# A change to a kernel

A Trainium2 kernel in raw Bass. Each change is traced through the code before it is run; then its result is given, and at the end why.

## The inputs

From the reference program:

~~~python
D_MODEL = 1024
BATCH = 1
SEQ = 1024
DEPTH = 1
BRANCH_WIDTH = D_MODEL // 2
HEAD_DIM = 64
N_BRANCH = 4
CONV_WIDTH_A = BRANCH_WIDTH
CONV_K = 3
NSA_HEADS = BRANCH_WIDTH // HEAD_DIM
NSA_KV_GROUPS = 2
NSA_REP = NSA_HEADS // NSA_KV_GROUPS
NSA_WIDTH = NSA_HEADS * HEAD_DIM
KV_WIDTH = NSA_KV_GROUPS * HEAD_DIM
CMP_BLOCK = 32
CMP_STRIDE = 16
SLC_BLOCK = 64
SLC_TOPN = 16
WIN = 512
Q_BLOCK = 128
NEG = -1e30
FORCE = 1e6
POOL_WINDOWS = (2, 4, 8, 16)
POOL_GROUPS = len(POOL_WINDOWS)
POOL_GROUP_DIM = BRANCH_WIDTH // POOL_GROUPS
POOL_WIDTH = BRANCH_WIDTH
SGU_CHUNK = 128
SGU_GROUPS = 4
SGU_WIDTH = BRANCH_WIDTH
SGU_GROUP_DIM = SGU_WIDTH // SGU_GROUPS
D_FF = 2816
FF_CONV_K = 3
RMS_EPS = 1e-6
IN_SPLITS = (CONV_WIDTH_A, CONV_WIDTH_A, CONV_WIDTH_A, NSA_WIDTH, 6 * KV_WIDTH, 3 * NSA_HEADS,
             POOL_WIDTH, 2 * SGU_WIDTH, N_BRANCH * D_MODEL)
N_IN = sum(IN_SPLITS)
kernel_name = 'hybrid_gated_parallel_mixer'
_drawn_inputs = setup_inputs
def setup_inputs(seed: int = 0) -> dict:
    key = jax.random.key(seed)
    k = jax.random.split(key, 20)
    f32 = jnp.float32
    nrm = lambda kk, shape: jax.random.normal(kk, shape, f32)
    L = DEPTH
    return {
        'x': nrm(k[0], (BATCH, SEQ, D_MODEL)),
        'norm1_g': 1.0 + 0.1 * nrm(k[1], (L, D_MODEL)),
        'w_in': nrm(k[2], (L, D_MODEL, N_IN)) * D_MODEL ** -0.5,
        'conv_a_w': nrm(k[3], (L, CONV_K, CONV_WIDTH_A)) * CONV_K ** -0.5,
        'qk_norm_g': 1.0 + 0.1 * nrm(k[4], (L, 4, HEAD_DIM)),
        'cmp_pe': 0.5 * nrm(k[5], (L, 2, CMP_BLOCK, HEAD_DIM)),
        'cmp_w1': nrm(k[6], (L, 2, CMP_BLOCK * HEAD_DIM, HEAD_DIM)) * (CMP_BLOCK * HEAD_DIM) ** -0.5,
        'cmp_w2': nrm(k[7], (L, 2, HEAD_DIM, HEAD_DIM)) * HEAD_DIM ** -0.5,
        'pool_w': nrm(k[8], (L, POOL_GROUPS, POOL_GROUP_DIM, POOL_GROUP_DIM)) * POOL_GROUP_DIM ** -0.5,
        'pool_scale': 1.0 + 0.1 * nrm(k[9], (L, POOL_WIDTH)),
        'sgu_norm_g': 1.0 + 0.1 * nrm(k[10], (L, SGU_WIDTH)),
        'sgu_w': nrm(k[11], (L, SGU_GROUPS, SGU_CHUNK, SGU_CHUNK)) * SGU_CHUNK ** -0.5,
        'sgu_b': 1.0 + 0.1 * nrm(k[12], (L, SGU_GROUPS, SGU_CHUNK)),
        'w_branch': nrm(k[13], (L, N_BRANCH, BRANCH_WIDTH, D_MODEL)) * BRANCH_WIDTH ** -0.5,
        'w_o': nrm(k[14], (L, D_MODEL, D_MODEL)) * D_MODEL ** -0.5,
        'norm2_g': 1.0 + 0.1 * nrm(k[15], (L, D_MODEL)),
        'w_up': nrm(k[16], (L, D_MODEL, 2 * D_FF)) * D_MODEL ** -0.5,
        'conv_ff_w': nrm(k[17], (L, FF_CONV_K, D_FF)) * FF_CONV_K ** -0.5,
        'w_down': nrm(k[18], (L, D_FF, D_MODEL)) * D_FF ** -0.5,
    }
def setup_inputs(seed=0):
    import zlib
    import numpy as np
    out = dict(_drawn_inputs(seed))
    spreads = {}
    factors = {'qk_norm_g': 8.0, 'sgu_norm_g': 2.76}
    for name, (base, spread) in spreads.items():
        noise = np.random.default_rng([zlib.crc32(name.encode()), seed]).standard_normal(out[name].shape)
        drawn = base * np.exp(spread * noise) if base else spread * noise
        out[name] = __import__('jax').numpy.asarray(drawn.astype(out[name].dtype))
    for name, factor in factors.items():
        out[name] = (out[name] * factor).astype(out[name].dtype)
    return out
~~~

## The kernel

This version passes the check below. Parts that the changes do not touch are left out, as marked.

~~~python
from contextlib import ExitStack
import numpy as np
import concourse.bass as bass
from concourse import mybir
ALU = mybir.AluOpType
ACT = mybir.ActivationFunctionType
F32 = mybir.dt.float32
F32R = mybir.dt.float32r
BF16 = mybir.dt.bfloat16
AX = mybir.AxisListType.X
P = 128
S = 1024
DM = 1024
BW = 512
# ... lines 15 to 17 left out
CMP_STRIDE = 16
CMP_BLOCK = 32
WIN = 512
D_FF = 2816
# ... lines 22 to 24 left out
TT = S // P
KT = DM // P
BK = BW // P
FT = D_FF // P
HALF = 512
NCMP = (S - CMP_BLOCK) // CMP_STRIDE + 1
CW = NCMP + 1
L16 = CMP_BLOCK // 2
KV = GROUPS * HD
COL_Q = 3 * BW
COL_KV = COL_Q + BW
# ... lines 36 to 46 left out
CHAIN_TURN = 8 * TT + 11 + 2 * 3 * TT + 1
C_CA = 0
# ... lines 49 to 56 stand in the diff
    def enter(self, i, per_turn):
        self.base, self.at, self.per_turn = i * per_turn, self.n, per_turn
    def leave(self, turns):
        assert self.n - self.at == self.per_turn, (self.n - self.at, self.per_turn)
        self.n, self.base = self.at + turns * self.per_turn, 0
# ... lines 62 to 64 left out
    def wait(self):
        self.eng.wait_ge(self.sem, self.base + self.n)
    def link(self, ins):
# ... lines 68 to 74 stand in the diff
    if n > 0:
        eng.wait_ge(semaphore, base + n)
TILE_ORDER = list(range(TT - 1, -1, -1))
COMPRESS = (3, 6, 10)
def attention_tasks():
    tasks = []
    for i in TILE_ORDER:
        first = max(0, i - WIN // P)
# ... lines 83 to 103 left out
    slots, at = [], 0
    for u in range(len(units) + LAG + 4):
        slot = dict(n=u, pieces=[], unit=None, values=None, turn=None, sum=None, final=None, evacuate=None)
# ... lines 107 to 115 left out
        for n, last in enumerate(last_unit):
# ... lines 117 to 127 left out
def build(nc, x, norm1_g, w_in, conv_a_w, qk_norm_g, cmp_pe, cmp_w1, cmp_w2, pool_w, pool_scale,
# ... lines 129 to 133 left out
    for slot in slots:
# ... lines 135 to 139 left out
    with ExitStack() as ctx:
        def place(name, at_kb, shape, dt):
            return nc.alloc_sbuf_tensor_at(name, shape, dt, offset=SBUF_BASE + int(at_kb * KB))
        def sem(name):
            return ctx.enter_context(nc.semaphore(name))
        actT_h = place("actT_h", 0, [P, KT, S], F32R)
        actT_l = place("actT_l", 32, [P, KT, S], F32R)
# ... lines 147 to 151 left out
        raw = place("raw", 96, [P, 2, 1024], F32)
# ... lines 153 to 199 left out
        sgu_g = place("sgu_g", 160, [P, BW], F32)
        sgu_bias = place("sgu_bias", 162, [P, BK, P], F32)
        sgu_w32 = place("sgu_w32", 164, [P, BK, P], F32)
# ... lines 203 to 208 left out
        wo_h = place("wo_h", 160, [P, KT, DM], F32R)
        wo_l0 = place("wo_l0", 192, [P, 2, DM], F32R)
        wo_l2 = place("wo_l2", 64, [P, KT - 2, DM], F32R)
        x2a = place("x2a", 202.5, [P, 4, TT], F32)
# ... lines 213 to 225 stand in the diff
            t = place(name, cur[0], shape, dt)
# ... lines 227 to 235 left out
        chan = small("chan", [P, CHAN])
# ... lines 237 to 258 left out
        bank = ctx.enter_context(nc.psum_tensor("bank", [P, 8, HALF], F32))
        flat = bank[:, :, :].rearrange("p b n -> p (b n)")
# ... lines 261 to 271 left out
        xT_done = sem("xT_done")
        norm_loaded = sem("norm_loaded")
        xh_done = sem("xh_done")
        xl_done = sem("xl_done")
# ... lines 276 to 316 left out
        pl_done = sem("pl_done")
        mm_done = sem("mm_done")
        freed = sem("freed")
# ... lines 320 to 323 left out
        obl_done = sem("obl_done")
# ... lines 325 to 335 left out
        sguc_loaded = sem("sguc_loaded")
# ... lines 337 to 349 left out
        mgh_done = sem("mgh_done")
# ... lines 351 to 364 stand in the diff
        passed = sem("passed")
# ... lines 366 to 381 left out
        def turned_tile(first_bank, t):
# ... lines 383 to 388 stand in the diff
            sp.dma_start(x_in[:, 0, :], x[0, 0:P, :]).then_inc(x_loaded[0], 16)
            sp.dma_start(norm1_b[:, :], norm1_g[0].partition_broadcast(P)).then_inc(norm_loaded, 16)
            for t in range(1, TT):
                sp.dma_start(x_in[:, t, :], x[0, t * P:(t + 1) * P, :]).then_inc(x_loaded[t], 16)
            for at, src, n in ((C_CA, conv_a_w[0].rearrange("j c -> (j c)"), 3 * BK),
                               (C_CF, conv_ff_w[0].rearrange("j c -> (j c)"), 3 * FT), (C_PS, pool_scale[0], BK)):
                sp.dma_start(chan_rows[at:at + n, :], src.rearrange("(k p) -> k p", p=P)).then_inc(const_loaded, 16)
# ... lines 396 to 401 left out
            for g in range(GROUPS):
# ... lines 403 to 405 left out
                for c in SPLIT_ORDER:
# ... lines 407 to 409 left out
                    elif c < 6:
                        if g and c == 2:
                            sp.wait_ge(qkT_done, g * TT)
                        for k in range(2):
                            kt = 2 * (c - 2) + k
                            cols = w_in[0, kt * P:(kt + 1) * P, COL_KV:COL_KV + 6 * KV].rearrange("p (j n) -> p j n", n=KV)
# ... lines 416 to 428 left out
            def load(m, slot, dst, src):
                sp.wait_ge(pl_done, m + 1)
                sp.sem_inc(passed, 1)
                sp.dma_start(dst, src).then_inc(piece_loaded[slot], 16)
            def ring_piece(slot, k=KT):
                return raw[:, slot, 0:k * P].rearrange("p (k n) -> p k n", k=k)
# ... lines 435 to 441 left out
            def sp_value(v):
                return v if isinstance(v, int) else sp.snap(v)
            with sp.Fori(0, KT // 2) as t:
                load_merge(1, t, PIECE["merge1"])
            for c in range(3 * BK):
                col = (BW, 2 * BW, 0)[c % 3] + (c // 3) * P
# ... lines 448 to 453 left out
            for c in range(BK):
                if c == 1:
                    sp.wait_ge(v_mm, TT)
                    sp.dma_start(pool_w32[:, :, :], pool_w[0].rearrange("g c d -> c g d")).then_inc(poolw_loaded, 16)
# ... lines 458 to 463 stand in the diff
                load_merge(3, t, PIECE["merge3"])
            for c in range(KT):
                load(PIECE["wo"] + c, c % 2, raw[:, c % 2, :], w_o[0, c * P:(c + 1) * P, :])
            sp.wait_ge(mgl_done, 1)
            sp.dma_start(norm2_b[:, :], norm2_g[0].partition_broadcast(P)).then_inc(norm_loaded, 16)
# ... lines 469 to 486 stand in the diff
        def _(pool):
# ... lines 488 to 494 left out
            nc.gpsimd.affine_select(out=ident[:, :], in_=ident[:, :], compare_op=ALU.not_equal, fill=1.0,
                                    base=0, pattern=[[-1, P]], channel_multiplier=1).then_inc(consts_made, 1)
            nc.gpsimd.affine_select(out=tri[:, :], in_=tri[:, :], compare_op=ALU.is_ge, fill=NEG,
                                    base=0, pattern=[[-1, P]], channel_multiplier=1).then_inc(consts_made, 1)
            nc.gpsimd.affine_select(out=wstart[:, :], in_=wstart[:, :], compare_op=ALU.is_gt, fill=NEG,
                                    base=0, pattern=[[1, P]], channel_multiplier=-1).then_inc(consts_made, 1)
            nc.gpsimd.affine_select(out=cmask[:, :, :], in_=cmask[:, :, :], compare_op=ALU.is_ge, fill=NEG,
                                    base=1 - CMP_BLOCK, pattern=[[P, TT], [-CMP_STRIDE, CW]],
                                    channel_multiplier=1).then_inc(consts_made, 1)
            nc.gpsimd.affine_select(out=any31[:, :], in_=any31[:, :], compare_op=ALU.is_ge, fill=0.0,
                                    base=1 - CMP_BLOCK, pattern=[[0, 1]], channel_multiplier=1).then_inc(consts_made, 1)
            pool.wait_ge(consts_made, 11)
            nc.gpsimd.tensor_copy(identb[:, :], ident[:, :]).then_inc(consts_made, 1)
            with pool.Fori(0, GROUPS) as g:
# ... lines 509 to 516 left out
                for slot in slots:
# ... lines 518 to 528 left out
                    if slot["sum"] is not None:
# ... lines 530 to 532 left out
                        nc.gpsimd.tensor_tensor(o[0], o[0], o[1], ALU.add).then_inc(pool_chain, 1)
                        pool.wait_ge(pool_chain, g * TT + i + 1)
                        nc.gpsimd.tensor_tensor(o[0], o[0], o[2], ALU.add).then_inc(summed, 1)
                pool.wait_ge(ol_done, g * TT + TT)
# ... lines 537 to 550 stand in the diff
                act.wait_ge(x_loaded[t], 16)
                if t:
# ... lines 553 to 650 left out
            def high_ring(turn, per, m, c, slot):
                act.wait_ge(piece_loaded[slot], turn * (per // 2 * 16) + (m // 2 * 16 + 16))
                act.wait_ge(mm_done, turn * per + (c + 1))
                nc.scalar.activation(ring_h[:, slot, :], raw[:, slot, :], ACT.Copy).then_inc(ph_done, 1)
# ... lines 655 to 742 left out
            with act.Fori(0, KT // 2 - 1) as t:
                merge(3, t, PIECE["merge3"], CHUNK["merge3"], 3 * KT)
            merge(3, KT // 2 - 1, PIECE["merge3"], CHUNK["merge3"], 3 * KT, last=True)
            act.wait_ge(mm_done, 2 + CHUNK["ff"] - 1)
            for k in range(KT):
# ... lines 748 to 754 stand in the diff
                    act.wait_ge(sq_done, TT + t)
                nc.scalar.activation(squares2[:, :], x2[:, t, :], ACT.Square, accum_out=ssq[:, t:t + 1]).then_inc(sq_done, 1)
            def root(t0, t1, count):
                act.wait_ge(xa_done, TT + count)
                nc.scalar.activation(x2a[:, 1, t0:t1], x2a[:, 0, t0:t1], ACT.Sqrt).then_inc(xr_done, 1)
# ... lines 760 to 762 left out
            for t in range(TT):
                if t < 4:
                    sum_of_squares(4 + t)
                act.wait_ge(xT_done, TT + t + 1)
# ... lines 767 to 794 stand in the diff
            def inverse_root(a, root, y, t, n, root_done, count):
                dve.wait_ge(root_done, count)
                ch.link(nc.vector.reciprocal(y, root))
                ch.link(nc.vector.tensor_tensor(t, y, y, ALU.mult))
                ch.link(nc.vector.tensor_tensor(t, t, a, ALU.mult))
                ch.link(nc.vector.tensor_scalar(t, t, -0.5, 1.5, ALU.mult, ALU.add))
# ... lines 801 to 807 stand in the diff
            ch.link(nc.vector.tensor_copy(vc_h[:, 0:HD], zc[0:CW, 0:HD]))
            ch.link(nc.vector.tensor_copy(vc_l[:, :], zc[0:CW, 0:HD + 1]))
            ch.link(nc.vector.tensor_scalar(vc_h[:, HD:HD + 1], zc[0:CW, 0:1], 1.0, None, ALU.add))
# ... lines 811 to 960 left out
            def low_ring(turn, m, slot):
                low(turn, 4, m, ring_l[:, slot, :], raw[:, slot, :], ring_h[:, slot, :])
# ... lines 963 to 981 left out
            def own(semaphore, value):
                dve.wait_ge(semaphore, value)
# ... lines 984 to 1104 left out
            def merged_low(k):
                own(acc_done, 2 + 3 * KT + k + 1)
                dve.wait_ge(mgh_done, k + 1)
                nc.vector.tensor_tensor(actT_l[:, k, :], merged[:, k, :], actT_h[:, k, :].bitcast(F32),
                        ALU.subtract).then_inc(mgl_done, 1)
                low(0, 4, PIECE["wo"] + k, wo_low(k), raw[:, k % 2, :], wo_h[:, k, :])
            def first_merged():
                merged_low(0)
                merged_low(1)
# ... lines 1114 to 1120 stand in the diff
                nc.vector.scalar_tensor_tensor(xn2[:, t % 2, :], x2[:, t, :], x2a[:, 2, t:t + 1], norm2_b[:, :],
                                               ALU.mult, ALU.mult).then_inc(xn_done, 1)
            def residual(t):
                dve.wait_ge(x_loaded[t], 32)
                dve.wait_ge(wo_mm, t + 1)
                b = 2 * (t % 4) if t < 4 else 2 * (t % 2)
                nc.vector.tensor_tensor(x2[:, t, :], x2[:, t, :], flat[:, b * HALF:(b + 2) * HALF],
                        ALU.add).then_inc(x2_done, 1)
# ... lines 1129 to 1140 left out
            for t in range(TT):
# ... lines 1142 to 1144 left out
                cols = slice(t * P, (t + 1) * P)
                nc.vector.tensor_tensor(actT_l[:, :, cols], turned_tile(4, t), actT_h[:, :, cols].bitcast(F32),
                                        ALU.subtract).then_inc(xl_done, 1)
                if t + 2 < TT:
# ... lines 1149 to 1198 stand in the diff
            for t in range(TT):
# ... lines 1200 to 1378 left out
            def chunk(turn, m, c, slot, k_tiles, ah, al, tile, normed_tiles=False):
                pe.wait_ge(pl_done, turn * 4 + (2 + m + 1))
                pe.wait_ge(freed, turn * 4 + (c + 1))
                product(k_tiles, lambda k: ring_h[:, slot, k * P:(k + 1) * P], lambda k: ring_l[:, slot, k * P:(k + 1) * P],
                        ah, al, 2 * tile, normed_tiles).then_inc(mm_done, 1)
# ... lines 1384 to 1474 left out
            def turn_normed(t):
                pe.wait_ge(xn_done, TT + t + 1)
                if t < 2:
                    pe.wait_ge(x2_done, t + 3)
                else:
                    pe.wait_ge(xl_done, TT + t - 1)
                for k in range(KT):
                    ins = nc.tensor.transpose(bank[:, 4 + 2 * (t % 2) + k // 4, (k % 4) * P:(k % 4 + 1) * P],
                                              xn2[:, t % 2, k * P:(k + 1) * P], ident[:, :])
                ins.then_inc(xT_done, 1)
            for t in range(TT - 3):
                if t < 4:
                    pe.wait_ge(x2_done, t + 1 if t < 2 else t + 3)
# ... lines 1488 to 1528 stand in the diff
        arrays[f"in_{name}"] = a
        args.append(nc.dram_tensor(f"in_{name}", a.shape, mybir.dt.from_np(a.dtype), kind="ExternalInput").ap())
    args.append(nc.dram_tensor("out_0", (1, S, DM), F32, kind="ExternalOutput").ap())
    build(nc, *args)
    return run(nc, [arrays], core_ids=[0]).results[0]["out_0"]
~~~

## The check

Each version is built for the chip and then run in the instruction-level simulator with its race detector on. The run must end, and the outputs must be finite and agree with the reference within bounds. A version can fail by a data race, a semaphore race, a deadlock, NaN or inf, wrong values, a read of memory that it has not written, or a refusal by the build. The simulator fills memory that was never written with NaN and refuses most reads of bytes that still belong to an earlier tile.

## Change 1, to the kernel above

~~~diff
--- before.py
+++ after.py
@@ -49,8 +49,13 @@
 C_CF = C_CA + 3 * BK
 C_PS = C_CF + 3 * FT
 CHAN = C_PS + BK
+DMA_SCRATCH = 2048
 SBUF_BASE = 16512
+SBUF_LOW = (DMA_SCRATCH - 16384) / 1024
 KB = 1024
+DIRECT = 2
+SEVENS = FT - DIRECT
+NB = 4
 class Chain:
     def __init__(self, eng, sem):
         self.eng, self.sem, self.n, self.base, self.at = eng, sem, 0, 0, 0
@@ -68,7 +73,7 @@
         self.mark(ins)
         self.wait()
 STAGES = (("merge1", 16, 16), ("conv", 12, 12), ("merge0", 16, 16), ("v", 4, 0), ("pool", 4, 4), ("merge2", 16, 16),
-          ("u", 4, 4), ("merge3", 16, 16), ("wo", 8, 0), ("ff", 2 * FT, 2 * FT))
+          ("u", 4, 4), ("merge3", 16, 16), ("wo", 8, 0), ("ff", 0, 0))
 PIECE = {name: sum(n for _, n, _ in STAGES[:i]) for i, (name, _, _) in enumerate(STAGES)}
 CHUNK = {name: sum(n for _, _, n in STAGES[:i]) for i, (name, _, _) in enumerate(STAGES)}
 def after(eng, semaphore, base, n):
@@ -213,13 +218,20 @@
         xn2 = place("xn2", 88, [P, 2, DM], F32)
         norm2_b = place("norm2_b", 152, [P, DM], F32)
         squares2 = place("squares2", 156, [P, DM], F32)
-        wd_raw = place("wd_raw", 64, [P, 2, DM], F32)
-        wd_h = place("wd_h", 72, [P, 2, DM], F32R)
-        wd_l = place("wd_l", 80, [P, 2, DM], F32R)
-        ffc = place("ffc", 88, [P, 2, S], F32)
-        ffa_h = place("ffa_h", 152, [P, 2, S], F32R)
-        ffa_l = place("ffa_l", 160, [P, 2, S], F32R)
-        ffg = place("ffg", 168, [P, 2, S + 2], F32)
+        block_h = place("block_h", 104, [P, NB, HALF], F32R)
+        block_l = place("block_l", 112, [P, NB, HALF], F32R)
+        ffc = place("ffc", 64, [P, S], F32)
+        ffa_h = place("ffa_h", 68, [P, S], F32R)
+        ffa_l = place("ffa_l", 72, [P, S], F32R)
+        wd_raw = place("wd_raw", 84, [P, DM], F32)
+        wd_h = place("wd_h", 88, [P, DM], F32R)
+        wd_l = place("wd_l", 92, [P, DM], F32R)
+        ffd = place("ffd", 200, [P, HALF], F32)
+        side = [place(f"side{i}", -6 + 2 * i, [P, HALF], F32) for i in range(3)]
+        t1_h, t1_l, t2_h, t2_l, t3_h, t3_l, t4_h, t4_l = (
+            place(name, at, [P, 4, HALF], F32R) for name, at in (
+                ("t1_h", SBUF_LOW), ("t1_l", 76), ("t2_h", 152), ("t2_l", 160), ("t3_h", 168), ("t3_l", 176),
+                ("t4_h", 184), ("t4_l", 192)))
         cur = [202.75]
         def small(name, shape, dt=F32):
             n = int(np.prod(shape[1:])) * (2 if dt == BF16 else 4)
@@ -351,14 +363,29 @@
         mgl_done = sem("mgl_done")
         wo_mm = sem("wo_mm")
         x2_done = sem("x2_done")
-        gcopy_done = sem("gcopy_done")
-        ffc_done = sem("ffc_done")
+        fw_loaded = sem("fw_loaded")
+        side_done = sem("side_done")
+        fh_done = sem("fh_done")
+        fl_done = sem("fl_done")
+        f_mm = sem("f_mm")
+        fhalf_mm = sem("fhalf_mm")
+        seed_done = sem("seed_done")
+        fe_done = sem("fe_done")
+        upper_done = sem("upper_done")
+        other_done = sem("other_done")
+        tap_done = sem("tap_done")
+        conv_done = sem("conv_done")
         silu_done = sem("silu_done")
+        gated_up = sem("gated_up")
         ffh_done = sem("ffh_done")
         ffl_done = sem("ffl_done")
-        wd_loaded = [sem("wd_loaded0"), sem("wd_loaded1")]
+        wd_loaded = sem("wd_loaded")
         wdh_done = sem("wdh_done")
         wdl_done = sem("wdl_done")
+        whole_done = sem("whole_done")
+        tdiff_done = sem("tdiff_done")
+        th_done = sem("th_done")
+        tl_done = sem("tl_done")
         d_mm = sem("d_mm")
         d_done = sem("d_done")
         out_done = sem("out_done")
@@ -383,6 +410,18 @@
             b = first_bank + 2 * (t % 2)
             return bank[:, b:b + 2, :].rearrange("p b (k n) -> p (b k) n", n=P)
         MIXED = ((), (0, 1, 2, 3), (4, 5, 6, 7), ())
+        raw_block = [raw[:, i // 2, i % 2 * HALF:(i % 2 + 1) * HALF] for i in range(4)]
+        operand_of = (side[0][:, :], raw_block[0], side[2][:, :], raw_block[1], side[1][:, :], raw_block[3], side[2][:, :])
+        side_of = {0: 1, 2: 3, 4: 2, 6: 4}
+        def corner(a, k0, half):
+            return a[:, k0:k0 + 4, half * HALF:(half + 1) * HALF]
+        b11, b12, b21, b22 = ((corner(actT_h, 4 * i, j), corner(actT_l, 4 * i, j)) for i in range(2) for j in range(2))
+        t1, t2, t3, t4 = ((h[:, :, :], l[:, :, :]) for h, l in ((t1_h, t1_l), (t2_h, t2_l), (t3_h, t3_l), (t4_h, t4_l)))
+        def first_op(u):
+            return u * 4 if isinstance(u, int) and u <= DIRECT else u * 7 - DIRECT * 3
+        def tap(u, j):
+            at = u + (C_CF + j * FT)
+            return chan[:, at:at + 1] if isinstance(u, int) else chan[:, bass.ds(at, 1)]
         block = ctx.enter_context(nc.Block())
         @block.sync
         def _(sp):
@@ -458,6 +497,11 @@
                 load(PIECE["pool"] + c, c % 2, ring_piece(c % 2), w_in_k[:, :, COL_POOL + c * P:COL_POOL + (c + 1) * P])
             with sp.Fori(0, KT // 2) as t:
                 load_merge(2, t, PIECE["merge2"])
+            sp.wait_ge(obl_done, 2 * BK)
+            sp.dma_start(sgu_g[:, :], sgu_norm_g[0].partition_broadcast(P)).then_inc(sguc_loaded, 16)
+            sp.dma_start(sgu_bias[:, :, :].rearrange("p g t -> p (g t)"),
+                         sgu_b[0].rearrange("g t -> (g t)").partition_broadcast(P)).then_inc(sguc_loaded, 16)
+            sp.dma_start(sgu_w32[:, :, :], sgu_w[0].rearrange("g t s -> t g s")).then_inc(sguc_loaded, 16)
             for c in range(BK):
                 load(PIECE["u"] + c, c % 2, ring_piece(c % 2), w_in_k[:, :, COL_SGU + c * P:COL_SGU + (c + 1) * P])
             with sp.Fori(0, KT // 2) as t:
@@ -469,18 +513,35 @@
             for t in range(TT):
                 sp.wait_ge(mgl_done, t + 1)
                 sp.dma_start(x2[:, t, :], x[0, t * P:(t + 1) * P, :]).then_inc(x_loaded[t], 16)
-            with sp.Fori(0, FT // 2) as t:
-                cols = [sp.snap((t * 2 + a) * P + up * D_FF) for a in range(2) for up in range(2)]
-                rows = [sp.snap(t * (2 * P * DM) + a * P * DM) for a in range(2)]
-                for c in range(4):
-                    load(t * 4 + (PIECE["ff"] + c), c % 2, ring_piece(c % 2),
-                         w_up[0].rearrange("(k p) n -> p k n", p=P)[:, :, bass.ds(cols[c], P)])
-                for a in range(2):
-                    sp.wait_ge(wdl_done, t * 2 + (a + 1))
-                    sp.dma_start(wd_raw[:, a, :], w_down[0].rearrange("r n -> (r n)")[bass.ds(rows[a],
-                            P * DM)].rearrange("(p n) -> p n", p=P)).then_inc(wd_loaded[a], 16)
+            w_up_k = w_up[0].rearrange("(k p) n -> p k n", p=P)
+            w_down_flat = w_down[0].rearrange("r n -> (r n)")
+            def up_columns(u):
+                for i, col in enumerate((u * P, u * P + D_FF)):
+                    at = bass.ds(sp_value(col), P)
+                    sp.dma_start(ring_piece(i), w_up_k[:, :, at]).then_inc(fw_loaded, 16)
+            def down_rows(u):
+                at = bass.ds(sp_value(u * (P * DM)), P * DM)
+                sp.dma_start(wd_raw[:, :], w_down_flat[at].rearrange("(p n) -> p n", p=P)).then_inc(wd_loaded, 16)
+            sp.wait_ge(pl_done, 2 + PIECE["ff"])
+            up_columns(0)
+            sp.wait_ge(wo_mm, TT)
+            down_rows(0)
+            sp.wait_ge(fl_done, 4)
+            up_columns(1)
+            sp.wait_ge(wdl_done, 1)
+            down_rows(1)
+            sp.wait_ge(fl_done, 8)
+            up_columns(2)
+            with sp.Fori(0, SEVENS - 1) as t:
+                sp.wait_ge(wdl_done, t + DIRECT)
+                down_rows(t + DIRECT)
+                sp.wait_ge(fl_done, t * 7 + (4 * DIRECT + 6))
+                sp.wait_ge(side_done, t * 4 + 4)
+                up_columns(t + (DIRECT + 1))
+            sp.wait_ge(wdl_done, FT - 1)
+            down_rows(FT - 1)
             for t in range(TT):
-                sp.wait_ge(d_done, 2 + (FT // 2 - 1) * TT + t + 1)
+                sp.wait_ge(d_done, 2 + (FT - 1) * TT + t + 1)
                 sp.dma_start(out[0, t * P:(t + 1) * P, :], x2[:, t, :]).then_inc(out_done, 16)
             sp.wait_ge(out_done, 16 * TT)
         @block.gpsimd
@@ -537,14 +598,45 @@
             pool.wait_ge(v_mm, TT)
             nc.gpsimd.iota(pool_t16[:, :], pattern=[[1, 16]], base=1, channel_multiplier=0,
                            allow_small_or_imprecise_dtypes=True).then_inc(iota_done, 1)
-            pool.wait_ge(obl_done, 2 * BK)
-            pool.dma_start(sgu_g[:, :], sgu_norm_g[0].partition_broadcast(P)).then_inc(sguc_loaded, 16)
-            pool.dma_start(sgu_bias[:, :, :].rearrange("p g t -> p (g t)"),
-                           sgu_b[0].rearrange("g t -> (g t)").partition_broadcast(P)).then_inc(sguc_loaded, 16)
-            pool.dma_start(sgu_w32[:, :, :], sgu_w[0].rearrange("g t s -> t g s")).then_inc(sguc_loaded, 16)
             pool.wait_ge(sguc_loaded, 48)
             nc.gpsimd.affine_select(out=sgu_w32[:, :, :], in_=sgu_w32[:, :, :], compare_op=ALU.is_ge, fill=0.0,
                                     base=0, pattern=[[0, BK], [-1, P]], channel_multiplier=1).then_inc(sguw_masked, 1)
+            def whole(out_, b, k):
+                return nc.gpsimd.tensor_tensor(out_, b[0][:, k, :].bitcast(F32), b[1][:, k, :].bitcast(F32), ALU.add)
+            def minus(out_, a, b):
+                return nc.gpsimd.tensor_tensor(out_, a, b, ALU.subtract)
+            s0, s1, s2 = (x[:, :] for x in side)
+            pool.wait_ge(xl_done, 2 * TT)
+            for k in range(4):
+                pool.wait_ge(whole_done, 2 * k + 2)
+                minus(s0, s1, s0).then_inc(tdiff_done, 1)
+                if k:
+                    pool.wait_ge(tl_done, 4 * k - 1)
+                    pool.wait_ge(tdiff_done, 6 * k)
+                whole(s2, b22, k).then_inc(tdiff_done, 1)
+                pool.wait_ge(tdiff_done, 6 * k + 2)
+                minus(s1, s2, s1).then_inc(tdiff_done, 1)
+                pool.wait_ge(tdiff_done, 6 * k + 3)
+                minus(s2, s2, s0).then_inc(tdiff_done, 1)
+                pool.wait_ge(tl_done, 4 * k + 2)
+                whole(s1, b21, k).then_inc(tdiff_done, 1)
+                pool.wait_ge(tdiff_done, 6 * k + 5)
+                minus(s1, s1, s2).then_inc(tdiff_done, 1)
+            pool.wait_ge(tl_done, 16)
+            pool.wait_ge(tdiff_done, 24)
+            with pool.Fori(0, SEVENS) as t:
+                base = t * 7 + 4 * DIRECT
+                pool.wait_ge(fw_loaded, t * 32 + 32 * (DIRECT + 1))
+                pool.wait_ge(fl_done, base - 6)
+                minus(s0, raw_block[0], raw_block[2]).then_inc(side_done, 1)
+                pool.wait_ge(fl_done, base - 2)
+                nc.gpsimd.tensor_tensor(s1, raw_block[2], raw_block[3], ALU.add).then_inc(side_done, 1)
+                pool.wait_ge(fl_done, base)
+                pool.wait_ge(side_done, t * 4 + 2)
+                minus(s2, s1, raw_block[0]).then_inc(side_done, 1)
+                pool.wait_ge(fl_done, base + 3)
+                pool.wait_ge(side_done, t * 4 + 3)
+                minus(s2, raw_block[1], s2).then_inc(side_done, 1)
         @block.scalar
         def _(act):
             def input_squares(t):
@@ -748,7 +840,25 @@
                 act.wait_ge(acc_done, 2 + 3 * KT + k + 1)
                 nc.scalar.activation(actT_h[:, k, :], merged[:, k, :], ACT.Copy).then_inc(mgh_done, 1)
                 high(PIECE["wo"] + k, k % 2, wo_h[:, k, :], raw[:, k % 2, :])
-            high_ring(0, 4, PIECE["ff"], CHUNK["ff"], 0)
+            def high_block(u, o):
+                n = first_op(u) + o
+                sevens = not (isinstance(u, int) and u < DIRECT)
+                if sevens and o in side_of:
+                    act.wait_ge(side_done, (u - DIRECT) * 4 + side_of[o])
+                else:
+                    act.wait_ge(fw_loaded, u * 32 + 32)
+                if isinstance(u, int) and u == 0:
+                    act.wait_ge(mm_done, 2 + CHUNK["ff"])
+                elif o >= 4:
+                    act.wait_ge(f_mm, n - 3)
+                elif isinstance(u, int) and u <= DIRECT:
+                    act.wait_ge(f_mm, n - 3)
+                else:
+                    act.wait_ge(f_mm, n - (3 if o == 3 else 2) + (0 if o < 3 else -3))
+                src = operand_of[o] if sevens else raw_block[o]
+                nc.scalar.activation(block_h[:, o % 4, :], src, ACT.Copy).then_inc(fh_done, 1)
+            for o in range(4):
+                high_block(0, o)
             def sum_of_squares(t):
                 act.wait_ge(x2_done, t + 1)
                 if t:
@@ -767,28 +877,95 @@
                 nc.scalar.activation(actT_h[:, :, t * P:(t + 1) * P], turned_tile(4, t), ACT.Copy).then_inc(xh_done, 1)
                 if t < 4:
                     root(4 + t, 5 + t, 2 + t)
-            def ff(turn, last=False):
-                m0, c0 = PIECE["ff"], CHUNK["ff"]
-                for a in range(2):
-                    high_ring(turn, 4, m0 + 2 * a + 1, c0 + 2 * a + 1, 1)
-                    act.wait_ge(mm_done, turn * 4 + (2 + c0 + 2 * a + 1))
-                    nc.scalar.activation(ffg[:, a, 2:], flat[:, 0:1024], ACT.Copy).then_inc(gcopy_done, 1)
-                    if a == 1:
-                        for k in range(2):
-                            act.wait_ge(wd_loaded[k], turn * 16 + 16)
-                            if not (isinstance(turn, int) and turn == 0):
-                                act.wait_ge(d_mm, turn * TT)
-                            nc.scalar.activation(wd_h[:, k, :], wd_raw[:, k, :], ACT.Copy).then_inc(wdh_done, 1)
-                    if not (last and a == 1):
-                        high_ring(turn, 4, m0 + 2 * a + 2, c0 + 2 * a + 2, 0)
-                    act.wait_ge(ffc_done, turn * 2 + (a + 1))
-                    nc.scalar.activation(ffc[:, a, :], ffc[:, a, :], ACT.Silu).then_inc(silu_done, 1)
-                    act.wait_ge(freed, turn * 4 + (4 + c0 + 2 * a + 2))
-                    nc.scalar.activation(ffa_h[:, a, :], ffc[:, a, :], ACT.Copy).then_inc(ffh_done, 1)
-            ff(0)
-            with act.Fori(1, FT // 2 - 1) as t:
-                ff(t)
-            ff(FT // 2 - 1, last=True)
+            def first_tap(u, half, ready):
+                act.wait_ge(*ready)
+                if not (isinstance(u, int) and u == 0):
+                    act.wait_ge(ffl_done, u * 2 + (half - 1))
+                nc.scalar.activation(ffc[:, half * HALF:(half + 1) * HALF], bank[:, half, :], ACT.Copy,
+                                     scale=tap(u, 2)).then_inc(tap_done, 1)
+            def silu(u, half):
+                act.wait_ge(conv_done, u * 4 + (2 * half + 2))
+                o_ = ffc[:, half * HALF:(half + 1) * HALF]
+                nc.scalar.activation(o_, o_, ACT.Silu).then_inc(silu_done, 1)
+            def high_ff(u, half):
+                act.wait_ge(gated_up, u * 2 + (half + 1))
+                if not (isinstance(u, int) and u == 0):
+                    act.wait_ge(d_mm, u * TT + (4 * half + 4 - TT))
+                cols = slice(half * HALF, (half + 1) * HALF)
+                nc.scalar.activation(ffa_h[:, cols], ffc[:, cols], ACT.Copy).then_inc(ffh_done, 1)
+            def high_down(u):
+                act.wait_ge(wd_loaded, u * 16 + 16)
+                if not (isinstance(u, int) and u == 0):
+                    act.wait_ge(d_mm, u * TT)
+                else:
+                    act.wait_ge(xT_done, 2 * TT)
+                nc.scalar.activation(wd_h[:, :], wd_raw[:, :], ACT.Copy).then_inc(wdh_done, 1)
+            def last_bank(u, done):
+                act.wait_ge(f_mm, done)
+                if not (isinstance(u, int) and u == 0):
+                    act.wait_ge(gated_up, u * 2)
+                nc.scalar.activation(ffd[:, :], bank[:, 3, :], ACT.Copy).then_inc(fe_done, 1)
+            def high_t(k):
+                for i, (at, t_, s_) in enumerate(((1, t1, 0), (3, t3, 1), (4, t2, 2), (6, t4, 1))):
+                    act.wait_ge(tdiff_done, 6 * k + at)
+                    nc.scalar.activation(t_[0][:, k, :], side[s_][:, :], ACT.Copy).then_inc(th_done, 1)
+            first_tap(0, 0, (fhalf_mm, 1))
+            silu(0, 0)
+            high_t(0)
+            high_ff(0, 0)
+            high_block(1, 0)
+            first_tap(0, 1, (f_mm, 2))
+            silu(0, 1)
+            high_block(1, 1)
+            high_block(1, 2)
+            last_bank(0, 4)
+            high_block(1, 3)
+            high_ff(0, 1)
+            high_down(0)
+            high_t(1)
+            first_tap(1, 0, (fhalf_mm, 3))
+            silu(1, 0)
+            high_t(2)
+            high_block(2, 0)
+            high_ff(1, 0)
+            first_tap(1, 1, (f_mm, 6))
+            silu(1, 1)
+            high_block(2, 1)
+            high_t(3)
+            last_bank(1, 8)
+            high_ff(1, 1)
+            high_down(1)
+            def seven(u, last=False):
+                n = first_op(u)
+                high_block(u, 2)
+                if not (isinstance(u, int) and u == DIRECT):
+                    first_tap(u - 1, 1, (f_mm, n))
+                high_block(u, 3)
+                if not (isinstance(u, int) and u == DIRECT):
+                    silu(u - 1, 1)
+                high_block(u, 4)
+                if not (isinstance(u, int) and u == DIRECT):
+                    high_ff(u - 1, 1)
+                last_bank(u, n + 1)
+                act.wait_ge(f_mm, n + 2)
+                act.wait_ge(conv_done, u * 4)
+                nc.scalar.activation(bank[:, 1, :], bank[:, 0, :], ACT.Copy).then_inc(seed_done, 1)
+                high_block(u, 5)
+                high_block(u, 6)
+                first_tap(u, 0, (f_mm, n + 4))
+                silu(u, 0)
+                if not last:
+                    high_block(u + 1, 0)
+                    high_block(u + 1, 1)
+                high_ff(u, 0)
+                high_down(u)
+            seven(DIRECT)
+            with act.Fori(DIRECT + 1, FT - 1) as u:
+                seven(u)
+            seven(FT - 1, last=True)
+            first_tap(FT - 1, 1, (f_mm, first_op(FT)))
+            silu(FT - 1, 1)
+            high_ff(FT - 1, 1)
         @block.vector
         def _(dve):
             ch = Chain(dve, dve_chain)
@@ -801,7 +978,6 @@
                 ch.link(nc.vector.tensor_tensor(y, y, t, ALU.mult))
             dve.sem_inc(freed, 4)
             dve.sem_inc(pl_done, 2)
-            dve.sem_inc(wdl_done, 2)
             dve.sem_inc(acc_done, 2)
             dve.sem_inc(d_done, 2)
             dve.wait_ge(consts_made, 6)
@@ -1114,7 +1290,15 @@
             merge(3, KT // 2 - 1, PIECE["merge3"], CHUNK["merge3"], 3 * KT, last=True, beside=first_merged, beside_at=1)
             for k in range(2, KT):
                 merged_low(k)
-            low_ring(0, PIECE["ff"], 0)
+            def low_block(u, o):
+                n = first_op(u) + o
+                sevens = not (isinstance(u, int) and u < DIRECT)
+                dve.wait_ge(fh_done, n + 1)
+                src = operand_of[o] if sevens else raw_block[o]
+                nc.vector.tensor_tensor(block_l[:, o % 4, :], src, block_h[:, o % 4, :].bitcast(F32),
+                                        ALU.subtract).then_inc(fl_done, 1)
+            for o in range(4):
+                low_block(0, o)
             def normed(t):
                 if t >= 2:
                     dve.wait_ge(xT_done, TT + t - 1)
@@ -1149,50 +1333,126 @@
                     normed(t + 2)
                 if t < 4:
                     second_norm(4 + t, 5 + t, 2 + t)
-            ch.link(nc.vector.memset(ffg[:, :, 0:2], 0.0))
-            def add_down(turn, tiles=range(TT)):
+            def other_taps(u, half):
+                dve.wait_ge(tap_done, u * 2 + (half + 1))
+                at = half * HALF
+                for i, back in enumerate((1, 2)):
+                    lo = at if half else back
+                    if i:
+                        dve.wait_ge(conv_done, u * 4 + (2 * half + 1))
+                    nc.vector.scalar_tensor_tensor(ffc[:, lo:at + HALF], flat[:, lo - back:at + HALF - back], tap(u, 2 - back),
+                                                   ffc[:, lo:at + HALF], ALU.mult, ALU.add).then_inc(conv_done, 1)
+            def times_up(u, half, ready):
+                dve.wait_ge(silu_done, u * 2 + (half + 1))
+                dve.wait_ge(*ready)
+                o_ = ffc[:, half * HALF:(half + 1) * HALF]
+                nc.vector.tensor_tensor(o_, o_, ffd[:, :] if half else bank[:, 2, :], ALU.mult).then_inc(gated_up, 1)
+            def low_ff(u, half):
+                dve.wait_ge(ffh_done, u * 2 + (half + 1))
+                cols = slice(half * HALF, (half + 1) * HALF)
+                nc.vector.tensor_tensor(ffa_l[:, cols], ffc[:, cols], ffa_h[:, cols].bitcast(F32),
+                                        ALU.subtract).then_inc(ffl_done, 1)
+            def low_down(u):
+                dve.wait_ge(wdh_done, u + 1)
+                nc.vector.tensor_tensor(wd_l[:, :], wd_raw[:, :], wd_h[:, :].bitcast(F32), ALU.subtract).then_inc(wdl_done, 1)
+            def add_down(u, *tiles):
                 for t in tiles:
-                    dve.wait_ge(d_mm, (turn - 1) * TT + (t + 1))
+                    dve.wait_ge(d_mm, u * TT + (t + 1))
                     nc.vector.tensor_tensor(x2[:, t, :], x2[:, t, :], flat[:, (2 + t % 2) * 1024:(3 + t % 2) * 1024],
                                             ALU.add).then_inc(d_done, 1)
-            def ff(turn, last=False):
-                m0, c0 = PIECE["ff"], CHUNK["ff"]
-                for a in range(2):
-                    low_ring(turn, m0 + 2 * a + 1, 1)
-                    dve.wait_ge(gcopy_done, turn * 2 + (a + 1))
-                    dve.sem_inc(freed, 1)
-                    g_, o_ = ffg[:, a, :], ffc[:, a, :]
-                    taps = [chan[:, bass.ds(turn * 2 + (C_CF + j * FT + a), 1)] for j in range(3)]
-                    if not (isinstance(turn, int) and turn == 0):
-                        own(ffl_done, (turn - 1) * 2 + (a + 1))
-                    ch.link(nc.vector.tensor_scalar(o_, g_[:, 0:S], taps[0], None, ALU.mult))
-                    ch.link(nc.vector.scalar_tensor_tensor(o_, g_[:, 1:S + 1], taps[1], o_, ALU.mult, ALU.add))
-                    down_before = a == 0 and not (isinstance(turn, int) and turn == 0)
-                    if down_before:
-                        add_down(turn, range(1))
-                    nc.vector.scalar_tensor_tensor(o_, g_[:, 2:S + 2], taps[2], o_, ALU.mult, ALU.add).then_inc(ffc_done, 1)
-                    if down_before:
-                        add_down(turn, range(1, TT))
-                    if a == 1:
-                        for k in range(2):
-                            dve.wait_ge(wdh_done, turn * 2 + (k + 1))
-                            nc.vector.tensor_tensor(wd_l[:, k, :], wd_raw[:, k, :], wd_h[:, k, :].bitcast(F32),
-                                                    ALU.subtract).then_inc(wdl_done, 1)
-                    if not (last and a == 1):
-                        low_ring(turn, m0 + 2 * a + 2, 0)
-                    dve.wait_ge(silu_done, turn * 2 + (a + 1))
-                    dve.wait_ge(mm_done, turn * 4 + (2 + c0 + 2 * a + 2))
-                    nc.vector.tensor_tensor(o_, o_, flat[:, 1024:2048], ALU.mult).then_inc(freed, 1)
-                    dve.wait_ge(ffh_done, turn * 2 + (a + 1))
-                    nc.vector.tensor_tensor(ffa_l[:, a, :], o_, ffa_h[:, a, :].bitcast(F32),
-                            ALU.subtract).then_inc(ffl_done, 1)
-            ff(0)
-            with dve.Fori(1, FT // 2 - 1) as t:
-                ch.enter(t - 1, 4)
-                ff(t)
-                ch.leave(FT // 2 - 2)
-            ff(FT // 2 - 1, last=True)
-            add_down(FT // 2)
+            def whole(k):
+                if k:
+                    dve.wait_ge(tdiff_done, 6 * k)
+                for b, s_ in ((b11, side[0]), (b12, side[1])):
+                    nc.vector.tensor_tensor(s_[:, :], b[0][:, k, :].bitcast(F32), b[1][:, k, :].bitcast(F32),
+                                            ALU.add).then_inc(whole_done, 1)
+            def low_t(k):
+                for i, (t_, s_) in enumerate(((t1, 0), (t3, 1), (t2, 2), (t4, 1))):
+                    dve.wait_ge(th_done, 4 * k + i + 1)
+                    nc.vector.tensor_tensor(t_[1][:, k, :], side[s_][:, :], t_[0][:, k, :].bitcast(F32),
+                                            ALU.subtract).then_inc(tl_done, 1)
+            own(xl_done, 2 * TT)
+            whole(0)
+            other_taps(0, 0)
+            low_t(0)
+            times_up(0, 0, (fhalf_mm, 2))
+            low_ff(0, 0)
+            own(tl_done, 4)
+            whole(1)
+            low_block(1, 0)
+            other_taps(0, 1)
+            low_block(1, 1)
+            low_block(1, 2)
+            times_up(0, 1, (fe_done, 1))
+            low_block(1, 3)
+            low_ff(0, 1)
+            low_down(0)
+            low_t(1)
+            own(tl_done, 8)
+            whole(2)
+            other_taps(1, 0)
+            add_down(0, 0, 1)
+            low_t(2)
+            own(tl_done, 12)
+            whole(3)
+            times_up(1, 0, (fhalf_mm, 4))
+            add_down(0, 2)
+            low_block(2, 0)
+            add_down(0, 3)
+            low_ff(1, 0)
+            other_taps(1, 1)
+            low_block(2, 1)
+            add_down(0, 4)
+            low_t(3)
+            add_down(0, 5)
+            times_up(1, 1, (fe_done, 2))
+            add_down(0, 6, 7)
+            low_ff(1, 1)
+            low_down(1)
+            def seven(u, last=False):
+                n = first_op(u)
+                first = isinstance(u, int) and u == DIRECT
+                low_block(u, 2)
+                if not first:
+                    other_taps(u - 1, 1)
+                low_block(u, 3)
+                if not first:
+                    times_up(u - 1, 1, (other_done, u - DIRECT))
+                low_block(u, 4)
+                if not first:
+                    low_ff(u - 1, 1)
+                low_block(u, 5)
+                add_down(u - 1, 0)
+                dve.wait_ge(f_mm, n + 3)
+                dve.wait_ge(fe_done, u + 1)
+                nc.vector.tensor_tensor(bank[:, 2, :], ffd[:, :], bank[:, 1, :], ALU.add).then_inc(upper_done, 1)
+                low_block(u, 6)
+                add_down(u - 1, 1, 2, 3)
+                other_taps(u, 0)
+                add_down(u - 1, 4)
+                dve.wait_ge(f_mm, n + 5)
+                nc.vector.tensor_tensor(ffd[:, :], ffd[:, :], bank[:, 1, :], ALU.add).then_inc(other_done, 1)
+                if not last:
+                    low_block(u + 1, 0)
+                add_down(u - 1, 5)
+                times_up(u, 0, (f_mm, n + 6))
+                if not last:
+                    low_block(u + 1, 1)
+                add_down(u - 1, 6)
+                low_ff(u, 0)
+                add_down(u - 1, 7)
+                low_down(u)
+            seven(DIRECT)
+            with dve.Fori(DIRECT + 1, FT - 1) as u:
+                seven(u)
+            seven(FT - 1, last=True)
+            add_down(FT - 1, 0)
+            other_taps(FT - 1, 1)
+            add_down(FT - 1, 1)
+            times_up(FT - 1, 1, (other_done, SEVENS))
+            add_down(FT - 1, 2)
+            low_ff(FT - 1, 1)
+            add_down(FT - 1, 3, 4, 5, 6, 7)
         @block.tensor
         def _(pe):
             pe.wait_ge(consts_made, 12)
@@ -1488,41 +1748,97 @@
                     for k in range(KT):
                         output_products(4 + t, k, 2 * (t % 2))
                 turn_normed(t)
-            def down(turn):
-                pe.wait_ge(ffl_done, turn * 2)
-                pe.wait_ge(wdl_done, turn * 2 + 2)
-                for t in range(TT):
-                    pe.wait_ge(d_done, (turn - 1) * TT + (t + 1))
+            def down(u, *tiles):
+                for t in tiles:
+                    if t == 0:
+                        pe.wait_ge(wdl_done, u + 1)
+                    if t % 4 == 0:
+                        pe.wait_ge(ffl_done, u * 2 + (t // 4 + 1))
+                    if not (isinstance(u, int) and u == 0 and t < 2):
+                        pe.wait_ge(d_done, u * TT + (t + 1))
                     o = [bank[:, 4 + 2 * (t % 2) + h, :] for h in range(2)]
-                    for k in range(2):
-                        ah, al = (a[:, k, t * P:(t + 1) * P] for a in (ffa_h, ffa_l))
-                        for n, (av, w) in enumerate(((ah, wd_h), (ah, wd_l), (al, wd_h))):
-                            for h in range(2):
-                                ins = nc.tensor.matmul(o[h], av, w[:, k, h * HALF:(h + 1) * HALF],
-                                                       start=k == 0 and n == 0, stop=k == 1 and n == 2)
+                    ah, al = (a[:, t * P:(t + 1) * P] for a in (ffa_h, ffa_l))
+                    for n, (av, w) in enumerate(((ah, wd_h), (ah, wd_l), (al, wd_h))):
+                        for h in range(2):
+                            ins = nc.tensor.matmul(o[h], av, w[:, h * HALF:(h + 1) * HALF], start=n == 0, stop=n == 2)
                     ins.then_inc(d_mm, 1)
-            def ff(turn):
-                m0, c0 = PIECE["ff"], CHUNK["ff"]
-                for c in range(4):
-                    if not (isinstance(turn, int) and turn == 0 and c < 2):
-                        pe.wait_ge(freed, turn * 4 + (4 + c0 + c - 1))
-                    at_start = isinstance(turn, int) and turn == 0 and c == 0
-                    if at_start:
-                        pe.wait_ge(x2_done, TT - 1)
-                    chunk(turn, m0 + c, c0 + c, c % 2, KT, actT_h, actT_l, c % 2, normed_tiles=at_start)
-                    if c == 0 and not (isinstance(turn, int) and turn == 0):
-                        down(turn)
-            ff(0)
-            with pe.Fori(1, FT // 2 - 1) as t:
-                ff(t)
-            ff(FT // 2 - 1)
-            down(FT // 2)
+            def block_product(out_bank, slot, b, start, stop, seeded=False):
+                o = bank[:, out_bank, :]
+                for k in range(4):
+                    wh, wl = (a[:, slot, k * P:(k + 1) * P] for a in (block_h, block_l))
+                    nc.tensor.matmul(o, wh, b[0][:, k, :], start=start and k == 0, stop=False, skip_group_check=seeded)
+                    nc.tensor.matmul(o, wh, b[1][:, k, :], start=False, stop=False, skip_group_check=seeded)
+                    ins = nc.tensor.matmul(o, wl, b[0][:, k, :], start=False, stop=stop and k == 3, skip_group_check=seeded)
+                return ins
+            def direct(u, beside=()):
+                beside = iter(beside)
+                for half, row in ((0, (b11, b21)), (1, (b12, b22))):
+                    if u == 0:
+                        pe.wait_ge(xl_done, TT + 4 * (half + 1))
+                        pe.wait_ge(x2_done, TT - 1 + half)
+                    else:
+                        pe.wait_ge(conv_done, (u - 1) * 4 + 4)
+                    for o in range(4):
+                        if half == 0:
+                            pe.wait_ge(fl_done, u * 4 + o + 1)
+                        if o == 2:
+                            if u == 0:
+                                pe.wait_ge(x2_done, TT)
+                            elif half == 0:
+                                pe.wait_ge(gated_up, (u - 1) * 2 + 1)
+                            else:
+                                pe.wait_ge(fe_done, u)
+                        ins = block_product((half, half, 2 + half, 2 + half)[o], o, row[o % 2], o % 2 == 0, o % 2 == 1)
+                        if half:
+                            ins.then_inc(f_mm, 1)
+                        elif o % 2:
+                            ins.then_inc(fhalf_mm, 1)
+                        if u == 0 and half == 0 and o < 3:
+                            turn_normed(TT - 3 + o)
+                        for t in next(beside, ()):
+                            down(u - 1, t)
+            direct(0)
+            direct(1, ((), (0,), (1,), (2,), (3,), (4,), (5,), (6, 7)))
+            pe.wait_ge(tl_done, 16)
+            def seven(u):
+                n = first_op(u)
+                def operand(o):
+                    pe.wait_ge(fl_done, n + (o + 1))
+                operand(0)
+                pe.wait_ge(fe_done, u)
+                block_product(3, 0, t3, True, True).then_inc(f_mm, 1)
+                operand(1)
+                pe.wait_ge(conv_done, u * 4)
+                block_product(0, 1, b11, True, True).then_inc(f_mm, 1)
+                down(u - 1, 0)
+                operand(2)
+                pe.wait_ge(seed_done, (u - DIRECT) + 1)
+                block_product(1, 2, t2, False, True, seeded=True).then_inc(f_mm, 1)
+                down(u - 1, 1, 2)
+                operand(3)
+                block_product(0, 3, b21, False, True, seeded=True).then_inc(f_mm, 1)
+                down(u - 1, 3, 4)
+                operand(4)
+                pe.wait_ge(upper_done, (u - DIRECT) + 1)
+                block_product(1, 0, t1, False, True, seeded=True).then_inc(f_mm, 1)
+                down(u - 1, 5)
+                operand(5)
+                block_product(2, 1, t4, False, True, seeded=True).then_inc(f_mm, 1)
+                down(u - 1, 6, 7)
+                operand(6)
+                pe.wait_ge(other_done, (u - DIRECT) + 1)
+                block_product(1, 2, b22, False, True, seeded=True).then_inc(f_mm, 1)
+            seven(DIRECT)
+            with pe.Fori(DIRECT + 1, FT - 1) as u:
+                seven(u)
+            seven(FT - 1)
+            down(FT - 1, *range(TT))
 _INS = ["x", "norm1_g", "w_in", "conv_a_w", "qk_norm_g", "cmp_pe", "cmp_w1", "cmp_w2", "pool_w", "pool_scale",
         "sgu_norm_g", "sgu_w", "sgu_b", "w_branch", "w_o", "norm2_g", "w_up", "conv_ff_w", "w_down"]
 def kernel(**inputs):
     import concourse.bacc as bacc
     from concourse.bass_utils import run_bass_kernel_spmd as run
-    nc = bacc.Bacc("TRN2", target_bir_lowering=False, num_devices=1)
+    nc = bacc.Bacc("TRN2", target_bir_lowering=False, num_devices=1, dynamic_dma_scratch_size=DMA_SCRATCH)
     arrays, args = {}, []
     for name in _INS:
         a = np.ascontiguousarray(inputs[name])
~~~

### Trace

**1. The hunks, in order.**
- Constants: `DMA_SCRATCH`, `SBUF_LOW`, `DIRECT = 2`, `SEVENS = 20`, `NB`. `FT` is 22.
- `STAGES`: "ff" becomes (0, 0), so `PIECE["ff"]` and `CHUNK["ff"]` become totals.
- Buffers: `block_h/l`, `ffc`, `ffa_*`, `wd_*`, `ffd`, `side`, `t1..t4`.
- Semaphores: `gcopy_done`, `ffc_done` and the `wd_loaded` pair go. About twenty names arrive.
- Helpers: `operand_of`, `side_of`, `first_op`, `tap`, the quarters `b11..b22`.
- sync: the sgu loads move here, with new `up_columns` and `down_rows`.
- gpsimd: differences of quarters into `side`, then a loop of weight combinations.
- scalar: `high_block`, `first_tap`, `silu`, `high_t`, `seven`.
- vector: `low_block`, `other_taps`, `whole`, `low_t`, `seven`; the `wdl_done` preset goes.
- tensor: `direct`, `seven`, `down` on banks 0 to 7.
- `Bacc` takes `dynamic_dma_scratch_size`.

**2. Space below the base.** `SBUF_LOW` is -14 KiB, so `t1_h` starts at 16512 - 14336 = 2176, above the 2048 scratch bytes. Its 8 KiB end at -6, where `side[0]` begins; three 2 KiB sides end at 0, where `actT_h` starts. `block_h` (104 to 112) and `block_l` (112 to 120) follow `raw`'s 96 to 104. No overlap appears here.

**3. Overlays on older buffers.** `ffc`, `ffa_*`, `t1_l` and `wd_raw` (64 to 88) lie on `wo_l2`. `down_rows(0)` waits for `wo_mm` at `TT`. `first_tap(0, 0)` waits for `fhalf_mm` 1, which PE raises after every output product; the Trainium skill's TensorE page has matmuls completing in program order. `wd_h` and `wd_l` cover `xn2`: `act.wait_ge(xT_done, 2 * TT)` closes that. `t2_*` to `t4_*` cover `norm2_b`, `squares2`, `wo_h` and `wo_l0`; gpsimd begins its differences only at `xl_done` 16, after those uses. The earlier owner of `ffd`'s 200 to 202 KiB is in omitted lines.

**4. The algebra.** Raw blocks are A11 (0), A12 (1), A21 (2), A22 (3). gpsimd makes s0 = A11-A21, s1 = A21+A22, s2 = s1-A11, then s2 = A12-s2. On the other side t1 = B12-B11, t3 = B22-B12, t2 = B22-t1, t4 = B21-t2. Bank 0 gets A11·B11 + A12·B21. Bank 1 is seeded with A11·B11, gains (S2)t2, then (S1)t1, then (S4)B22. Bank 2 gets P7 plus bank 1 after op 2, plus A22·t4. `ffd` becomes P7 plus bank 1 after op 4. These are the gate and up halves of Winograd's form, with t4's sign matching the addition.

**5. Seeded accumulation.** Does an engine-written seed in banks 1 and 2 get added to? The Trainium skill's PSUM page says scalar and vector writes leave the bits alone, and a matmul without the first flag adds where they are set. `direct(0)` and `direct(1)` write all 512 columns and 128 partitions of both banks, and `seven` never starts a group there. The bits remain set, so the seed is kept.

**6. Slot reuse in `block_h`.** For unit 1, op o waits for `f_mm` o + 1, the second-half product of unit 0's op o. For unit 3 (first op 15): o=0 waits for 13, so op 4 of unit 2 (number 12) is done; o=2 waits for 15, op 6; o=3 waits for 12, op 3. The last unit, 21, begins at 141 and follows the same offsets. Each wait covers the previous user of the slot.

**7. Sync counts.** `up_columns(1)` waits for `fl_done` 4, `up_columns(2)` for 8. The loop runs t = 0 to 18: at t=0 it needs `wdl_done` 2, then `fl_done` 14 and `side_done` 4, and issues unit 3; t=18 issues unit 21. Then `down_rows(21)` waits for `wdl_done` 21. Each raw buffer is consumed before its refill.

**8. Scalar's first units, against gpsimd.** Scalar's printed order after unit 0 is:

`high_t(1)`, `first_tap(1, 0, ...)`, `silu(1, 0)`, `high_t(2)`, `high_block(2, 0)`, `high_ff(1, 0)`, `first_tap(1, 1, ...)`, `silu(1, 1)`, `high_block(2, 1)`, `high_t(3)`.

What does `high_block(2, 0)` wait for? `sevens = not (isinstance(u, int) and u < DIRECT)` with u = 2 gives `not (2 < 2)`, True. `o = 0` is in `side_of`, with value 1. So `act.wait_ge(side_done, (u - DIRECT) * 4 + side_of[o])` is `side_done >= 1`.

**9. Who raises `side_done`?** The semaphore is created by this diff, and its only increments are the four instructions in gpsimd's `pool.Fori(0, SEVENS)`. Ahead of that loop stands `pool.wait_ge(tl_done, 16)`. `tl_done` rises only in `low_t`, four per k, so 16 needs the whole of `low_t(3)`. That waits for `th_done` 13, 14, 15 and 16. `th_done` rises only in `high_t`, and numbers 13 to 16 belong to `high_t(3)`.

`high_t(3)` is behind `high_block(2, 0)` on scalar. The Trainium skill's PSUM page calls the scalar, vector and gpsimd queues strict FIFO, and the wait stands in scalar's own stream, so nothing passes it. The cycle is: scalar at `side_done >= 1`, gpsimd at `tl_done >= 14` in its k = 3 pass, ahead of the wait for 16, vector unable to run `low_t(3)`, scalar's `high_t(3)` unissued.

**10. Could any preset or other path break the cycle?** Vector's presets are `freed`, `pl_done`, `acc_done` and `d_done`; none is `side_done`, `tl_done` or `th_done`. Vector itself stops sooner, at `low_block(2, 0)`, whose `dve.wait_ge(fh_done, n + 1)` is 9 while scalar has issued eight high blocks. PE then stalls in `direct(1)`: `down(0, 5)` needs `d_done` 6, four adds past the preset of 2, but `add_down(0, 3)` is behind `low_block(2, 0)`. sync waits for `wdl_done` 2. The stop does not depend on timing.

**11. Is that point reached without an earlier fault?** Gpsimd's `s2` rewrite waits for `tl_done` 4k-1 and `tdiff_done` 6k; `whole(k)` follows `own(tl_done, 4 * k)`. Bank 0 in `direct(0)` waits for `x2_done` 7, bank 2 for 8, matching `residual(6)` and `residual(7)`. Banks 4 to 7 are released by `xl_done` 16 before `down(0, 0)`. `other_taps` has one PSUM and one SBUF tensor input, and gpsimd touches only SBUF. No earlier failure shows in the printed lines.

**12. Weighing.** The wait cycle is certain on every schedule: `high_block(2, 0)` precedes `high_t(3)` on scalar, while its operand is made only after all four t slices. The low allocation and the omitted owner of `ffd` are merely possible concerns. The forecast is a run that stops with engines waiting on each other early in the feed-forward phase.

Verdict before the run: it deadlocks (chance of passing: 3 in 100).

### Result

The version deadlocked.

~~~text
DeadlockException: Deadlock detected!
simulate(): machine quiescent with 54 timeline(s) still parked — deadlock:
  core 0 I-11033: parked on SemWait { wait: SyncWait { sync_type: semaphore, id: 231, ant_name: Some("d_done"), wait_mode: sem_ge_imm, wait_value: Some(6), wait_reg: None }, receive_overhead_ns: 29 }
  core 0 I-11050: 
~~~

## Trying a fix

Steps 8 to 10 found it. The one legible wait, `d_done` 6, is PE's `down(0, 5)`; the rest of the 54 is cut. Repair must finish `high_t(3)` and `low_t(3)` before either engine takes unit 2's blocks, since `side` still holds t operands.

~~~diff
--- before.py
+++ after.py
@@ -927,11 +927,11 @@
             silu(1, 0)
             high_t(2)
-            high_block(2, 0)
             high_ff(1, 0)
             first_tap(1, 1, (f_mm, 6))
             silu(1, 1)
-            high_block(2, 1)
             high_t(3)
             last_bank(1, 8)
+            high_block(2, 0)
+            high_block(2, 1)
             high_ff(1, 1)
             high_down(1)
@@ -1398,13 +1398,13 @@
             times_up(1, 0, (fhalf_mm, 4))
             add_down(0, 2)
-            low_block(2, 0)
             add_down(0, 3)
             low_ff(1, 0)
             other_taps(1, 1)
-            low_block(2, 1)
             add_down(0, 4)
             low_t(3)
             add_down(0, 5)
             times_up(1, 1, (fe_done, 2))
+            low_block(2, 0)
+            low_block(2, 1)
             add_down(0, 6, 7)
             low_ff(1, 1)
~~~

`low_t(3)` now needs only `high_t(3)`, gpsimd's k = 3 differences and adds that PE can supply. `tl_done` reaches 16, the weight loop starts and `side_done` 1 follows. Blocks 0 and 1 keep their order, so `fh_done` and `fl_done` still number them. `down(0, 5)` gets its four adds before unit 2. The `seven` counts trace through units 2 and 3; a race or PSUM fault hidden behind the deadlock is the remaining risk. Chance of passing: 83 in 100.

The patched version passed the check.

The run confirms that moving unit 2's first blocks cures the deadlock; no hunk was tested alone, and the patched version was not run on a chip. It orders more than needed: the blocks also stand behind `last_bank(1, 8)` and `times_up(1, 1, ...)`, giving up that overlap. The forecast's "needs only" is false: vector's queue also puts `other_taps(1, 1)`, with its `tap_done` 4, before `low_t(3)`.

## Why change 1 failed

The rule is that a wait must not precede, in its own queue, work on which its increment depends. The cycle comes from the code, with the in-order queues of step 9. Before the change, `high_ring` waited for a load by sync and for PE, and no feed-forward operand came from gpsimd behind scalar's own later work. A chip would hang too (not run).

The trace in hindsight. Steps 8 and 9 decided it, and step 10 reached the very wait that the message prints.

Step 3 left the earlier owner of the `ffd` bytes open, because it rests on left-out lines. The patched version keeps that placement and the low allocation, and the simulator met no fault there, which settles neither for a chip. The space, slot waits and seeded accumulation of steps 2, 5 and 6 are unchanged in the patched version.

To carry over. When a schedule is interleaved by hand across in-order engine queues, follow each new or moved wait back to the increment that reaches its count, and check that no work on which that increment depends, through any chain of queues, stands later in the waiting queue. Do this especially where a special-cased unit (here u = 2) first switches to another engine's output.
